# Four-layer trunk: attention, short convolution, gated delta rule and feed-forward blocks

A Trainium2 kernel in Tile, and a series of changes to it. Each change is traced through the code, then its result is given.

The kernel keeps the activations `x` in SBUF as eight blocks of 128 features by 256 tokens and runs four layers, each a mixer (`moba`, `sconv` or `gdn`) followed by `ffn`. Operands are split into a high and a low F32R part, and TensorE adds three products per weight tile into PSUM banks tagged "mm", while the norms and attention scores use banks tagged "sm", with four slots for each tag. `Stream` loads the weight chunks in packing order, converts them ahead of use and hands them out through `take`. `Weave` interleaves side steps such as `Norm.steps` and `gate` with the main products by a model of time, which fixes the order in which instructions are traced. TensorE keeps that order under `tc.manual_schedule`, and Tile derives the semaphores and slot releases from it.

## The inputs

The reference program's inputs, by name, type and shape:

~~~text
x: float32 [1, 256, 1024]
mix_norm: float32 [4, 1024]
ffn_norm: float32 [4, 1024]
final_norm: float32 [1024]
moba_w_qkv: float32 [2, 1024, 3072]
moba_w_o: float32 [2, 1024, 1024]
sconv_w_in: float32 [1, 1024, 3072]
sconv_conv: float32 [1, 3, 1024]
sconv_w_out: float32 [1, 1024, 1024]
gdn_w_in: float32 [1, 1024, 4112]
gdn_conv: float32 [1, 4, 3072]
gdn_a_log: float32 [1, 8]
gdn_dt_bias: float32 [1, 8]
gdn_norm: float32 [1, 128]
gdn_w_o: float32 [1, 1024, 1024]
ffn_w_up: float32 [4, 1024, 5632]
ffn_conv: float32 [4, 3, 5632]
ffn_w_down: float32 [4, 2816, 1024]
~~~

## The kernel

This version passes the check below. Parts that the changes do not touch are left out, as marked.

~~~python
from contextlib import ExitStack
import numpy as np
import concourse.bass as bass
import concourse.tile as tile
from concourse import mybir
from concourse._compat import with_exitstack
F32 = mybir.dt.float32
F32R = mybir.dt.float32r
AF = mybir.ActivationFunctionType
ALU = mybir.AluOpType
PSUM = bass.MemoryType.PSUM
P = 128
D = 1024
T = 256
DEPTH = 4
KB = D // P
H = 8
FFN = 2816
FB = FFN // P
EPS = 1e-6
CH = 8
CW = CH * P
N_MOBA, N_SCONV, N_GDN = 2, 1, 1
G_H = 4
BLK = 16
NB = 6
GDN_FILL = "q0 q1 q2 q3 q4 q5 q6 q7 v0 z0 v1 v2 v3 z1 z2 z3"
PRIO = (1, 0)
WARM = 5
OUT = [slice(0, 1), slice(1, 3), slice(3, 5), slice(5, 7), slice(7, 8)]
TILE = 0.327
LAG = 1.75
L_HEAD, L_SOFTMAX, L_TURN, L_MIX, L_READY = 3.5, 9.0, 1.0, 2.5, 0.5
L_QK, L_V, L_LEN, L_SYS, L_BLOCKS, L_JOIN, L_XI, L_PM, L_OUT = 6.0, 6.0, 1.0, 0.5, 6.0, 13.0, 1.0, 2.5, 1.0
PV_MIX = 0
PV_FFN = PV_MIX + DEPTH * KB
PV_FIN = PV_FFN + DEPTH * KB
PV_SC = PV_FIN + KB
PV_GC = PV_SC + 3 * KB
PV_FC = PV_GC + 4 * 3 * KB
PV_GN = PV_FC + DEPTH * 3 * 2 * FB
PV_N = PV_GN + 1
C_ID = 0
C_ONE = C_ID + P
C_BASE = C_ONE + P
C_TRI = C_BASE + 3 * P
C_NEG = C_TRI + P
C_BD = C_NEG + P
C_LV = C_BD + P
C_UP = C_LV + P
C_EO = C_UP + P
C_ST = C_EO + 2
C_N = C_ST + 2 * H
def constants():
    i = np.arange(P)
    c = np.zeros((P, C_N), np.float32)
    c[:, C_ID:C_ID + P] = np.eye(P)
    c[:, C_ONE:C_ONE + P] = 1.0
    dist0 = i[:, None] - i[None, :]
    dist1 = P + i[:, None] - np.arange(2 * P)[None, :]
    base = np.concatenate([dist0, dist1], 1).astype(np.float32)
    c[:, C_BASE:C_BASE + 3 * P] = np.where(base >= 0, base, 1e33)
    c[:, C_TRI:C_TRI + P] = i[:, None] <= i[None, :]
    c[:, C_NEG:C_NEG + P] = np.where(i[None, :] >= i[:, None], 0.0, -1e30)
    c[:, C_ST:C_ST + 2 * H] = i[:, None] % (2 * H) == np.arange(2 * H)[None, :]
    b = i // BLK
    c[:, C_BD:C_BD + P] = b[:, None] // 2 == b[None, :] // 2
    lower = (b[:, None] == b[None, :] + 1) & (b[:, None] % 2 == 1)
    c[:, C_LV:C_LV + P] = np.where(lower, -1.0, 0.0)
    c[:, C_UP:C_UP + P] = lower.T
    c[:, C_EO:C_EO + 2] = b[:, None] % 2 == np.arange(2)[None, :]
    return c
def plan(n_k, *cuts):
    return [(g, ks) for groups, cut in cuts for ks in (range(cut), range(cut, n_k)) for g in groups if ks]
PAIRS = [(n, n + 1) for n in range(0, KB, 2)]
PLAN_ALL = plan(KB, (PAIRS, KB))
PLAN_HALVES = plan(KB, (PAIRS, KB // 2))
PLAN_DOWN = plan(FB, (PAIRS[:2], FB - 5), (PAIRS[2:3], FB), ([(KB - 2,), (KB - 1,)], FB))
QK_GROUPS = [(0, 1)] + [(h,) for h in range(2, H)]
class Stream:
    RAW, AHEAD, FINE = 4, 5, 4
    def __init__(self, nc, pool, dram, n):
        self.nc, self.pool, self.dram, self.n = nc, pool, dram, n
        self.raw, self.parts = {}, {}
        self.loaded = self.split = self.piece = 0
        self.at = 0
        self.later = []
    def pieces(self, c):
        n = 2 if c < self.FINE else 1
        return [slice(i * CW // n, (i + 1) * CW // n) for i in range(n)]
    def load_piece(self):
        c = self.loaded
        if c < self.n:
            if self.piece == 0:
                self.raw[c] = self.pool.tile([P, CW], F32, name="wraw", bufs=self.RAW)
            s = self.pieces(c)[self.piece]
            self.nc.sync.dma_start(out=self.raw[c][:, s], in_=self.dram[c][:, s])
            self.piece += 1
            if self.piece == len(self.pieces(c)):
                self.loaded, self.piece = c + 1, 0
                if c >= 8 and self.later:
                    out, src = self.later.pop(0)
                    self.nc.sync.dma_start(out=out, in_=src)
    def load(self):
        c = self.loaded
        while self.loaded == c and c < self.n:
            self.load_piece()
    def convert(self):
        c = self.split
        if c < self.n:
# ... lines 111 to 113 left out
            hi = self.pool.tile([P, CW], F32R, name="whi", bufs=self.AHEAD + 1)
            lo = self.pool.tile([P, CW], F32R, name="wlo", bufs=self.AHEAD + 1)
# ... lines 116 to 120 left out
            self.load()
    def take(self, n=1):
        c, o = divmod(self.at, CH)
        if o == 0:
            self.parts.pop(c - 1, None)
            while self.split < min(self.n, c + self.AHEAD):
                self.convert()
        self.at += n
        hi, lo = self.parts[c]
        s = slice(o * P, (o + n) * P)
        return hi[:, s], lo[:, s]
class Weave:
    def __init__(self):
        self.t, self.done, self.steps = 0.0, {}, []
    def set(self, name, lag=0.0):
        self.done[name] = self.t + lag
    def add(self, step):
        self.steps.append([self.t, step])
    def due(self, at):
        return max((self.done.get(n, 1e9) for n in at), default=self.t) if isinstance(at, tuple) else at
    def pump(self):
        while True:
            step = next((s for s in self.steps if self.due(s[0]) <= self.t), None)
            if step is None:
                return
            try:
                cost, wait = next(step[1])
                self.t += cost
                step[0] = wait if isinstance(wait, tuple) else self.t + wait
            except StopIteration:
                self.steps.remove(step)
    def until(self, at):
        while self.due(at) > self.t:
            self.t = min([self.due(at)] + [self.due(s[0]) for s in self.steps])
            assert self.t < 1e9, (at, [s[0] for s in self.steps])
            self.pump()
    def run(self, fill):
        for f in fill:
            if isinstance(f, tuple):
                self.until(f)
            else:
                self.t += f
            self.pump()
        while self.steps:
            self.until(min(self.due(s[0]) for s in self.steps))
            self.pump()
@with_exitstack
def trunk(ctx: ExitStack, tc: tile.TileContext, xT, wstream, pvec, cst, wba, hv, out):
    nc = tc.nc
    V, S, G = nc.vector, nc.scalar, nc.gpsimd
    keep = ctx.enter_context(tc.tile_pool(name="keep", bufs=1))
    wpool = ctx.enter_context(tc.tile_pool(name="wpool", bufs=1))
    psum = ctx.enter_context(tc.tile_pool(name="psum", bufs=1, space=PSUM))
    tmp = ctx.enter_context(tc.tile_pool(name="tmp", bufs=2))
    x = keep.tile([P, KB, T], F32, name="x")
    xht = keep.tile([P, KB, T], F32R, name="xh")
    xlt = keep.tile([P, KB, T], F32R, name="xl")
    xh, xl = [[z[:, k, :] for k in range(KB)] for z in (xht, xlt)]
    pv = keep.tile([P, PV_N], F32, name="pv")
    cs = keep.tile([P, C_N], F32, name="cs")
    xg = []
    half8 = keep.tile([P, 2, 8], F32, name="half8")
    V.memset(half8[:, 0], -0.5)
    V.memset(half8[:, 1], 0.5)
    warm = keep.tile([P, 8], F32, name="warm")
# ... lines 186 to 195 left out
        def matmul(self, *a, **k):
            self.last = nc.tensor.matmul(*a, **k)
        def transpose(self, *a, **k):
            self.last = nc.tensor.transpose(*a, **k)
    PE = Tensor()
    idle = keep.tile([P, T], F32, name="idle")
    V.memset(idle, 0.0)
    for _ in range(WARM):
        PE.matmul(psum.tile([P, 512], F32, name="sm", bufs=4)[:, :T], lhsT=idle[:, :P], rhs=idle,
                  start=True, stop=True)
    def after(inst):
        tc.add_manual_dep(inst.ins, PE.last.ins.name, mybir.DependencyInfo(
            mybir.DependencyClass.NoSync, mybir.DependencyReason.SCHED_ONLY), reason="a DMA's latency")
# ... lines 209 to 211 left out
    def bank(tag, bufs=4):
        return psum.tile([P, 512], F32, name=tag, bufs=bufs)
    def col(c):
        return pv[:, c:c + 1]
    sums = []
    def feed(n, gain, square=True):
        xn = x[:, n, :]
        if gain is not None:
            S.activation(xh[n], xn, AF.Copy, scale=col(gain + n))
            V.scalar_tensor_tensor(xl[n], xn, col(gain + n), xh[n].bitcast(F32),
                                   op0=ALU.mult, op1=ALU.subtract)
        if square:
            squares(n, KB - 1 if gain is None else KB)
        if gain is None:
            S.activation(xg[0][:, n, :], xn, AF.Copy, scale=col(PV_FIN + n))
    def squares(n, apart=KB):
        if n == 0:
            sums.clear()
        sq = tmp.tile([P, T], F32, name="sq", bufs=5)
        S.activation(sq, x[:, n, :], AF.Square)
        if 0 < n < apart:
            G.tensor_add(sums[0], sums[0], sq)
        else:
            sums.append(sq)
    wv = Weave()
    ctx.enter_context(tc.manual_schedule(engines={mybir.EngineType.PE}))
    class Norm:
        def steps(self, copy=True):
            wv.done.pop("norm", None)
            if not sums:
                for n in range(KB):
                    squares(n)
            ps = bank("sm")
            for i, sq in enumerate(sums):
                for j in range(2):
                    PE.matmul(ps[:, j:j + 1], lhsT=sq[:, j * P:(j + 1) * P], rhs=ones[:, 0:1],
                              start=(i == 0 and j == 0), stop=(i == len(sums) - 1), skip_group_check=True)
            ms = tmp.tile([P, 2], F32, name="ms")
            V.tensor_scalar(ms, ps[:, 0:2], 1.0 / D, EPS, op0=ALU.mult, op1=ALU.add)
            self.rt = tmp.tile([P, 2], F32, name="rt")
            G.tensor_tensor(self.rt, ms, half8[:, 0, 0:2], op=ALU.pow)
            yield 0.3, 1.5 * LAG
            pb = bank("sm")
            for j in range(2):
                PE.matmul(pb[:, j * P:(j + 1) * P], lhsT=self.rt[:, j:j + 1].to_broadcast([P, P]), rhs=ident,
                          start=True, stop=True)
            self.rb = pb[:, :T]
            if copy:
                self.rb = tmp.tile([P, T], F32, name="rb")
                S.copy(self.rb, pb[:, :T])
            self.rb2 = self.rb.unsqueeze(1).to_broadcast([P, 2, T])
            wv.set("norm")
            yield 0.45, 0
    def product(ps, n, rh, rl):
        for k in range(n):
            wh, wl = ws.take()
            PE.matmul(ps, lhsT=wh, rhs=rh[k], start=(k == 0), stop=False, skip_group_check=True)
            PE.matmul(ps, lhsT=wh, rhs=rl[k], start=False, stop=False, skip_group_check=True)
            PE.matmul(ps, lhsT=wl, rhs=rh[k], start=False, stop=(k == n - 1), skip_group_check=True)
            yield TILE
    def products(pss, ks, n, rh, rl, width=2):
        for k in ks:
            for ps in pss:
                for g in range(width):
                    wh, wl = ws.take()
                    po = ps[:, g * T:(g + 1) * T]
                    first, last = k == 0 and g == 0, k == n - 1
                    PE.matmul(po, lhsT=wh, rhs=rh[k], start=first, stop=False, skip_group_check=True)
                    PE.matmul(po, lhsT=wh, rhs=rl[k], start=False, stop=False, skip_group_check=True)
                    PE.matmul(po, lhsT=wl, rhs=rh[k], start=False, stop=last, skip_group_check=True)
                yield width * TILE
    def pairs(z):
        return z.rearrange("p (g t) -> p g t", g=2)
    def residual(n_k, rh, rl, gain, order, needs=None):
        pss = {}
        for blocks, ks in order:
            n, w = blocks[0], len(blocks)
            if needs:
                yield needs[ks.start]
            if ks.start == 0:
                pss[n] = bank("mm")
            yield from products([pss[n]], ks, n_k, rh, rl, w)
            if ks.stop == n_k:
                xn = x[:, n:n + w, :]
                V.tensor_add(xn, xn, pss.pop(n)[:, :w * T].rearrange("p (g t) -> p g t", g=w))
                for n in blocks:
                    feed(n, gain)
    def split(dst_h, dst_l, src):
        S.copy(dst_h, src)
        V.tensor_sub(dst_l, src, dst_h.bitcast(F32))
    def conv(y, u, taps):
        S.activation(y, u, AF.Copy, scale=col(taps[0]))
        for d, c in enumerate(taps[1:], 1):
            V.scalar_tensor_tensor(y[:, d:], u[:, :T - d], col(c), y[:, d:], op0=ALU.mult, op1=ALU.add)
    def ffn(l, gain):
        base = PV_FC + l * 3 * 2 * FB
        nm = Norm()
        with tc.tile_pool(name=f"ffn{l}", bufs=1) as pool:
            ah = pool.tile([P, FB, T], F32R, name="ah")
            al = pool.tile([P, FB, T], F32R, name="al")
            def gate(j, ps):
                yield 0, ("norm",)
                u = pool.tile([P, 2, T], F32, name="u", bufs=2)
                V.tensor_mul(u, pairs(ps), nm.rb2)
                y = pool.tile([P, 2, T], F32, name="y", bufs=2)
                for g in range(2):
                    conv(y[:, g, :], u[:, g, :],
                         [base + k * 2 * FB + g * FB + j for k in (2, 1, 0)])
                S.activation(y[:, 0, :], y[:, 0, :], AF.Silu)
                a = pool.tile([P, T], F32, name="a", bufs=2)
                V.tensor_mul(a, y[:, 0, :], y[:, 1, :])
                split(ah[:, j, :], al[:, j, :], a)
            def fill():
                for j in range(FB):
                    ps = bank("mm")
                    yield from products([ps], range(KB), KB, xh, xl)
                    if j == 0:
                        wv.add(nm.steps())
                    wv.add(gate(j, ps))
                yield from residual(FB, [ah[:, j, :] for j in range(FB)], [al[:, j, :] for j in range(FB)],
                                    gain, PLAN_DOWN)
            wv.run(fill())
    def moba(gain):
        scale = P ** -0.5
        nm = Norm()
        with tc.tile_pool(name="moba", bufs=1) as pool:
            rq = pool.tile([P, 2, T], F32, name="rq")
            pT = pool.tile([P, H, 3, P], F32, name="pT")
            v = pool.tile([P, 2, D], F32, name="v")
            oh = pool.tile([P, H, T], F32R, name="oh")
            ol = pool.tile([P, H, T], F32R, name="ol")
            rows = (slice(0, P), slice(P, 3 * P))
            def head(h, ps):
                yield 0, ("norm",)
                if h == 0:
                    V.tensor_scalar(rq[:, 0, :], nm.rb, -scale, None, op0=ALU.mult)
                    V.tensor_copy(rq[:, 1, :], nm.rb)
                qk = pool.tile([P, 2, T], F32, name="qk", bufs=2)
                V.tensor_mul(qk, pairs(ps), rq)
                nb = pool.tile([P, 3 * P], F32, name="nb", bufs=2)
                S.mul(nb, cs[:, C_BASE:C_BASE + 3 * P], 2.0 ** -(h + 1))
                yield 0, L_HEAD
                sc = bank("sm")
                PE.matmul(sc[:, :P], lhsT=qk[:, 0, :P], rhs=qk[:, 1, :P], start=True, stop=True)
                PE.matmul(sc[:, P:3 * P], lhsT=qk[:, 0, P:], rhs=qk[:, 1, :], start=True, stop=True)
                p = pool.tile([P, 3 * P], F32, name="p", bufs=2)
                st = pool.tile([P, 6], F32, name="st", bufs=2)
                for i, s in enumerate(rows):
                    V.tensor_tensor_reduce(out=p[:, s], in0=sc[:, s], in1=nb[:, s], scale=1.0, scalar=3e38,
                                           op0=ALU.add, op1=ALU.min, accum_out=st[:, i:i + 1])
                    S.activation(p[:, s], p[:, s], AF.Exp, bias=st[:, i:i + 1], scale=-1.0,
                                 accum_out=st[:, 2 + i:3 + i])
                V.reciprocal(st[:, 4:6], st[:, 2:4])
                for i, s in enumerate(rows):
                    V.tensor_scalar(p[:, s], p[:, s], st[:, 4 + i:5 + i], None, op0=ALU.mult)
                yield 0.65, L_SOFTMAX
                pt = bank("sm")
                for i in range(3):
                    PE.transpose(pt[:, i * P:(i + 1) * P], p[:, i * P:(i + 1) * P], ident)
                S.copy(pT[:, h].rearrange("p a b -> p (a b)"), pt[:, :3 * P])
                wv.set(f"p{h}", L_TURN)
                yield 0.16, 0
            def mix(half, pss):
                for t in range(2):
                    S.activation(v[:, t, half * 512:(half + 1) * 512], pss[t], AF.Copy, scale=nm.rt[:, t:t + 1])
                yield 0, L_MIX
                for h in range(4 * half, 4 * half + 4):
                    yield 0, (f"p{h}",)
                    po = bank("sm")
                    hs = slice(h * P, (h + 1) * P)
                    PE.matmul(po[:, :T], lhsT=v[:, 0, hs], rhs=pT[:, h, 0:2, :], start=True, stop=False)
                    PE.matmul(po[:, P:T], lhsT=v[:, 1, hs], rhs=pT[:, h, 2, :], start=False, stop=True)
                    split(oh[:, h, :], ol[:, h, :], po[:, :T])
                    yield 0.65, 0
                wv.set(f"o{half}", L_READY)
            def fill():
                for n in list(wv.done):
                    if n != "norm":
                        wv.done.pop(n)
                for hs in QK_GROUPS:
                    pss = [bank("mm") for _ in hs]
                    yield from products(pss, range(KB), KB, xh, xl)
                    if hs[0] == 0:
                        wv.add(nm.steps())
                    for h, ps in zip(hs, pss):
                        wv.add(head(h, ps))
                for half in range(2):
                    pss = [bank("mm") for _ in range(2)]
                    for k in range(KB):
                        wh, wl = ws.take(4)
                        for t in range(2):
                            th, tl = xh[k][:, t * P:(t + 1) * P], xl[k][:, t * P:(t + 1) * P]
                            PE.matmul(pss[t], lhsT=th, rhs=wh, start=(k == 0), stop=False)
                            PE.matmul(pss[t], lhsT=tl, rhs=wh, start=False, stop=False)
                            PE.matmul(pss[t], lhsT=th, rhs=wl, start=False, stop=(k == KB - 1))
                        yield 4 * TILE
                    wv.add(mix(half, pss))
                yield from residual(H, [oh[:, h, :] for h in range(H)], [ol[:, h, :] for h in range(H)], gain,
                                    PLAN_HALVES, {0: ("o0",), KB // 2: ("o1",)})
            wv.run(fill())
    def sconv(gain):
        nm = Norm()
        with tc.tile_pool(name="sconv", bufs=1) as pool:
            r2 = pool.tile([P, T], F32, name="r2")
            yh = pool.tile([P, KB, T], F32R, name="yh")
            yl = pool.tile([P, KB, T], F32R, name="yl")
            def gate(j, pcx, pb):
                yield 0, ("norm",)
                if j == 0:
                    V.tensor_mul(r2, nm.rb, nm.rb)
                c = pool.tile([P, T], F32, name="c", bufs=2)
                V.tensor_mul(c, pcx[:, :T], r2)
                V.tensor_mul(c, c, pcx[:, T:])
                y = pool.tile([P, T], F32, name="y", bufs=2)
                conv(y, c, [PV_SC + k * KB + j for k in (2, 1, 0)])
                V.tensor_mul(y, y, nm.rb)
                V.tensor_mul(y, y, pb[:, :T])
                split(yh[:, j, :], yl[:, j, :], y)
            def fill():
                for j in range(KB):
                    pcx, pb = bank("mm"), bank("mm")
                    yield from products([pcx], range(KB), KB, xh, xl)
                    if j == 0:
                        wv.add(nm.steps())
                    yield from product(pb[:, :T], KB, xh, xl)
                    wv.add(gate(j, pcx, pb))
                yield from residual(KB, [yh[:, j, :] for j in range(KB)], [yl[:, j, :] for j in range(KB)], gain,
                                    PLAN_ALL)
            wv.run(fill())
    def gdn(gain):
        nm = Norm()
        NS = 2 * G_H
        with tc.tile_pool(name="gdn", bufs=1) as pool, \
                tc.tile_pool(name="gdn_dram", bufs=2, space=bass.MemoryType.DRAM) as dram:
            wb = pool.tile([P, KB, 2 * H], F32, name="wb")
            hp = pool.tile([P, 2 * H], F32, name="hp")
            nc.sync.dma_start(out=wb, in_=wba)
            nc.sync.dma_start(out=hp, in_=hv)
            ws2 = pool.tile([P, KB, 4 * H], F32R, name="ws2")
            S.copy(ws2[:, :, :2 * H], wb)
            V.tensor_sub(ws2[:, :, 2 * H:], wb, ws2[:, :, :2 * H].bitcast(F32))
            bt = pool.tile([P, 2, H], F32, name="bt")
            g = pool.tile([P, 2, H], F32, name="g")
            gc = pool.tile([P, 3, H], F32, name="gc")
            dl = pool.tile([P, H], F32, name="dl")
            eg = pool.tile([P, H], F32, name="eg")
            neg = pool.tile([P, H], F32, name="neg")
            yh, yl = {}, {}
            def big(dt=F32):
                return pool.tile([P, NS, P], dt, name="big", bufs=NB)
            def taps(q, h):
                return [PV_GC + k * 3 * KB + q * KB + h for k in (3, 2, 1, 0)]
            def gates():
                e = pool.tile([P, 2, H], F32, name="e")
                ea = pool.tile([P, H], F32, name="ea")
                pg = bank("sm")
                for k in range(KB):
                    PE.matmul(pg[:4 * H, :T], lhsT=ws2[:, k, :], rhs=xh[k], start=(k == 0), stop=False)
                    PE.matmul(pg[:4 * H, :T], lhsT=ws2[:, k, :], rhs=xl[k], start=False, stop=(k == KB - 1))
                yield 1.75, ("norm",)
                gs = pool.tile([4 * H, T], F32, name="gs")
                S.copy(gs, pg[:4 * H, :T])
                yield 0, LAG
                pba = bank("sm")
                for t in range(2):
                    PE.matmul(pba[:, t * 16:(t + 1) * 16], lhsT=gs[:, t * P:(t + 1) * P],
                              rhs=cs[:4 * H, C_ST:C_ST + 2 * H], start=True, stop=True)
                for t in range(2):
                    V.tensor_scalar(bt[:, t, :], pba[:, t * 16:t * 16 + H], nm.rt[:, t:t + 1], None, op0=ALU.mult)
                    V.scalar_tensor_tensor(g[:, t, :], pba[:, t * 16 + H:t * 16 + 16], nm.rt[:, t:t + 1], hp[:, H:],
                                           op0=ALU.mult, op1=ALU.add)
                yield 0.1, 0
                S.activation(bt, bt, AF.Exp, scale=-1.0)
                S.activation(e, g, AF.Abs)
                S.activation(e, e, AF.Exp, scale=-1.0)
                S.activation(ea, hp[:, :H], AF.Exp)
                S.activation(e, e, AF.Ln, bias=1.0)
                V.tensor_scalar(bt, bt, 1.0, None, op0=ALU.add)
                V.reciprocal(bt, bt)
                V.scalar_tensor_tensor(g, g, 0.0, e, op0=ALU.max, op1=ALU.add)
                V.scalar_tensor_tensor(g, g, -1.0, ea.unsqueeze(1).to_broadcast([P, 2, H]),
                                       op0=ALU.mult, op1=ALU.mult)
                yield 0, 5 * LAG
                pg = bank("sm")
                PE.matmul(pg[:, 0:2 * H], lhsT=tri, rhs=g.rearrange("p a b -> p (a b)"), start=True, stop=False,
                          skip_group_check=True)
                PE.matmul(pg[:, 2 * H:3 * H], lhsT=ones, rhs=g[:, 0, :], start=False, stop=True,
                          skip_group_check=True)
                V.tensor_copy(gc.rearrange("p a b -> p (a b)"), pg[:, :3 * H])
                V.tensor_sub(dl, gc[:, 2, :], gc[:, 0, :])
# ... lines 502 to 509 left out
                def __init__(self, h0):
                    self.h0, self.y = h0, []
# ... lines 512 to 527 left out
            def queries_keys(h, ps):
                yield 0, ("norm",)
                u = pool.tile([P, 2, T], F32, name="u", bufs=4)
                V.tensor_mul(u, pairs(ps), nm.rb2)
                y = pool.tile([P, 2, T], F32, name="yqk", bufs=H)
                for q in range(2):
                    conv(y[:, q, :], u[:, q, :], taps(q, h))
                yield 0, (f"d{G_H}",)
                S.activation(y, y, AF.Silu)
                halves[h // G_H].y.append(y)
                wv.set(f"q{h}", L_QK)
            def lengths(s):
                s.kt = pool.tile([P, G_H, P], F32, name="kt", bufs=2)
                s.rn = pool.tile([P, 2, NS], F32, name="rn", bufs=2)
                sj = pool.tile([P, 2, NS], F32, name="sj", bufs=2)
                sw = pool.tile([P, G_H], F32, name="sw", bufs=2)
                sm = pool.tile([P, 2, NS], F32, name="sums", bufs=2)
                for a in range(G_H):
# ... lines 546 to 551 left out
                    for i in range(4):
                        q, t = divmod(i, 2)
                        m = 2 * a + t
                        jk = pool.tile([P, P], F32, name="jk", bufs=1)
# ... lines 556 to 562 left out
                s.sk = pool.tile([P, NS], F32, name="sk", bufs=2)
# ... lines 564 to 569 left out
            def systems(s):
                s.aq = pool.tile([P, NS, 2, P], F32, name="aq", bufs=2)
# ... lines 572 to 587 left out
                d1 = dram.tile([NS * row], F32, name="d1")
# ... lines 589 to 595 left out
            def invert(s):
                nb, d1 = P // BLK, s.d1
                bl = pool.tile([NS * nb, BLK, BLK], F32, name="bl", bufs=1)
# ... lines 599 to 602 left out
                xb = pool.tile([NS * nb, BLK, BLK], F32, name="xb", bufs=1)
                xm = pool.tile([NS * nb, BLK, BLK], F32, name="xm", bufs=1)
# ... lines 605 to 613 left out
                d2 = dram.tile([NS, nb, BLK, BLK], F32, name="d2")
                nc.sync.dma_start(out=d2.rearrange("m b j i -> (m b) j i"), in_=xb)
                xc = pool.tile([P, NS, BLK], F32, name="xc", bufs=1)
                with nc.allow_non_contiguous_dma(reason="16 values of a block's row"):
                    nc.sync.dma_start(out=xc, in_=d2.rearrange("m b j i -> (b j) m i"))
                s.xt32 = pool.tile([P, NS, 2, BLK], F32, name="xt32", bufs=2)
# ... lines 620 to 622 left out
            def turn(s):
                s.xi32 = pool.tile([P, NS, 2 * BLK], F32, name="xi32", bufs=2)
                V.transpose(s.xi32.rearrange("p m i -> p (m i)"), s.xt32.rearrange("p m e i -> p (m e i)"))
            def join16(s):
# ... lines 627 to 648 left out
                s.xt, s.xi = big(), pool.tile([P // 2, NS, P // 2], F32, name="xi", bufs=2)
# ... lines 650 to 658 left out
            def join_half(s, n, starts, lower, xi, xt):
# ... lines 660 to 666 left out
                pm = pool.tile([P, NS, n], F32, name="m4", bufs=6)
# ... lines 668 to 682 left out
            def values(h, ps):
# ... lines 684 to 687 left out
                u = pool.tile([P, 2, T], F32, name="u", bufs=4)
                V.tensor_mul(u, pairs(ps), nm.rb2)
                y = pool.tile([P, 2, T], F32, name="u", bufs=4)
# ... lines 691 to 706 left out
            def solve(s, t):
                pw = bank("sm")
                for a in range(G_H):
                    PE.matmul(pw[:, a * P:(a + 1) * P], lhsT=s.xt[:, 2 * a + t, :], rhs=s.r[:, t, a, :],
                              start=True, stop=True)
                w = pool.tile([P, G_H, P], F32, name="m4", bufs=6)
                S.copy(w.rearrange("p a i -> p (a i)"), pw)
                return w
            def scores(s, t, w):
                po = bank("sm")
                for a in range(G_H):
                    PE.matmul(po[:, a * P:(a + 1) * P], lhsT=s.aq[:, 2 * a + t, 0, :], rhs=w[:, a, :],
                              start=True, stop=True)
                return po
            def finish(s, t, o):
                if t == 0:
                    s.og = big().rearrange("p (a t) i -> p a t i", t=2)
                jk = pool.tile([P, P], F32, name="jk", bufs=1)
                f = pool.tile([P, 2, G_H], F32, name="f", bufs=2)
# ... lines 726 to 732 left out
                on = pool.tile([P, G_H, P], F32, name="m4", bufs=6)
# ... lines 734 to 742 left out
            def half(s):
                yield from lengths(s)
                yield 0, L_SYS
                yield from systems(s)
                yield from invert(s)
                yield from join16(s)
                yield from join_half(s, 32, (0, 64), (0,), lambda r, m: s.xi32[r, m, :],
                                     lambda r, m: s.xt32[r, m].rearrange("p e i -> p (e i)"))
                yield from join_half(s, 64, (0,), (), lambda r, m: s.xi[:, m, :], lambda r, m: s.xt[r, m, r])
                yield 0, (f"v{s.h0}", f"v{s.h0 + 2}")
                w = solve(s, 0)
                yield 0.87, LAG
                pst = bank("sm")
                for a in range(G_H):
                    PE.matmul(pst[:, a * P:(a + 1) * P], lhsT=s.kt[:, a, :], rhs=w[:, a, :], start=True, stop=True)
                st = pool.tile([P, G_H, P], F32, name="m4", bufs=6)
                S.copy(st.rearrange("p a i -> p (a i)"), pst)
                po = scores(s, 0, w)
                yield 1.74, LAG / 2
                wv.add(finish(s, 0, po.rearrange("p (a i) -> p a i", a=G_H)))
                ps = bank("sm")
                for a in range(G_H):
                    PE.matmul(ps[:, a * P:(a + 1) * P], lhsT=s.y[a][:, 1, P:], rhs=st[:, a, :],
                              start=True, stop=True)
                for a in range(G_H):
                    h = s.h0 + a
                    V.scalar_tensor_tensor(s.r[:, 1, a, :], ps[:, a * P:(a + 1) * P], neg[:, h:h + 1],
                                           s.r[:, 1, a, :], op0=ALU.mult, op1=ALU.add)
                pq = bank("sm")
                for a in range(G_H):
                    PE.matmul(pq[:, a * P:(a + 1) * P], lhsT=s.y[a][:, 0, P:], rhs=st[:, a, :],
                              start=True, stop=True)
                qs = pool.tile([P, G_H, P], F32, name="m4", bufs=6)
                V.tensor_mul(qs, pq.rearrange("p (a i) -> p a i", a=G_H),
                             eg[:, s.h0:s.h0 + G_H].unsqueeze(2).to_broadcast([P, G_H, P]))
                yield 1.74, LAG
                w = solve(s, 1)
                yield 0.87, LAG
                po = scores(s, 1, w)
                V.tensor_add(qs, qs, po.rearrange("p (a i) -> p a i", a=G_H))
                yield 0.87, LAG
                yield from finish(s, 1, qs)
                for h in range(s.h0, s.h0 + G_H, 2):
                    yield 0, (f"z{h}", f"f{s.h0}")
                    output(h)
                wv.set(f"o{s.h0 // G_H}", L_OUT)
            zs = {}
            def gate(h, ps):
                yield 0, ("norm",)
                z = zs[h] = pool.tile([P, 2, T], F32, name="z", bufs=4)
                V.tensor_mul(z, pairs(ps), nm.rb2)
                S.activation(z, z, AF.Silu)
                wv.set(f"z{h}")
            def output(h):
                n, a = divmod(h, G_H)
                if a == 0:
                    yh[n], yl[n] = [big(F32R).rearrange("p (a t) i -> p a (t i)", t=2) for _ in range(2)]
                    for b in range(G_H):
                        yhs[h + b], yls[h + b] = yh[n][:, b, :], yl[n][:, b, :]
                z = zs.pop(h)
                o2 = halves[n].og[:, a:a + 2].rearrange("p a t i -> p a (t i)")
                V.scalar_tensor_tensor(z, o2, col(PV_GN), z, op0=ALU.mult, op1=ALU.mult)
                split(yh[n][:, a:a + 2, :], yl[n][:, a:a + 2, :], z)
            halves = [Half(0), Half(G_H)]
            yhs, yls = {}, {}
            def fill():
                for n in list(wv.done):
                    if n != "norm":
                        wv.done.pop(n)
                for job in GDN_FILL.split():
                    ps = bank("mm")
                    yield from products([ps], range(KB), KB, xh, xl)
                    if job == "q0":
                        wv.add(nm.steps())
                        wv.add(gates())
                        for n in PRIO:
                            wv.add(half(halves[n]))
                    n = int(job[1:])
                    wv.add({"q": queries_keys, "v": values, "z": gate}[job[0]](n if job[0] == "q" else 2 * n, ps))
                yield from residual(KB, yhs, yls, gain, PLAN_HALVES, {0: ("o0",), KB // 2: ("o1",)})
            wv.run(fill())
    for n in range(KB):
        feed(n, PV_MIX, square=False)
    subs = []
    for l in range(DEPTH):
        kind = l % 3
        subs.append((lambda g, l=l, kind=kind: moba(g) if kind == 0 else sconv(g) if kind == 1
                     else gdn(g), PV_FFN + l * KB))
        subs.append((lambda g, l=l: ffn(l, g), PV_MIX + (l + 1) * KB if l + 1 < DEPTH else None))
    for f, g in subs:
        if g is None:
            fin = ctx.enter_context(tc.tile_pool(name="fin", bufs=1))
            xg.append(fin.tile([P, KB, T], F32, name="xg"))
        f(g)
    nm = Norm()
    wv.add(nm.steps(copy=False))
    wv.run([])
    for i, n in enumerate(OUT):
        o = xg[0][:, n, :]
        V.tensor_mul(o, o, nm.rb.unsqueeze(1).to_broadcast([P, n.stop - n.start, T]))
        (nc.scalar if i % 2 else nc.sync).dma_start(out=out[:, n], in_=o)
def tiles(w, cols):
    k = w.shape[0] // P
    t = w.reshape(k, P, w.shape[1] // P, P).transpose(2, 0, 1, 3)
    return t[np.asarray(cols)].reshape(-1, P, P)
def turns(t, n, g):
    return t.reshape(-1, g, n, P, P).transpose(0, 2, 1, 3, 4)
def planned(w, order):
    t = tiles(w, range(KB)).reshape(KB, -1, P, P)
    return np.concatenate([t[list(g), ks.start:ks.stop].swapaxes(0, 1).reshape(-1, P, P) for g, ks in order])
def pack(t):
    return t.reshape(-1, CH, P, P).transpose(0, 2, 1, 3).reshape(-1, P, CW)
def layout(a):
    a = {k: np.asarray(v) for k, v in a.items()}
    parts = []
    n_of = [0, 0, 0]
    for l in range(DEPTH):
# ... lines 860 to 862 left out
        if kind == 0:
            w = a["moba_w_qkv"][j]
            qk = [turns(tiles(w, [c for h in hs for c in (h, H + h)]), KB, 2 * len(hs)) for hs in QK_GROUPS]
            parts.append(pack(np.concatenate([t.reshape(-1, P, P) for t in qk])))
            v = w[:, 2 * D:].reshape(KB, P, 2, 4, P).transpose(2, 0, 3, 1, 4).reshape(-1, P, P)
# ... lines 868 to 898 left out
def kernel(**inputs):
# ... lines 900 to 903 left out
    args = [nc.dram_tensor(n, v.shape, mybir.dt.from_np(v.dtype), kind="ExternalInput").ap()
            for n, v in arrays.items()]
    args.append(nc.dram_tensor("out", (P, KB, T), F32, kind="ExternalOutput").ap())
# ... lines 907 to 912 left out
~~~

## The check

Each version is built for the chip and then run in the instruction-level simulator with its race detector on. The run must end, and the outputs must be finite and agree with the reference within bounds. A version can fail by a data race (a PSUM bank conflict among them), a semaphore race, a deadlock, NaN or inf, wrong values, a read of memory that it has not written, or a refusal by the build. The simulator fills memory that was never written with NaN and refuses most reads of bytes that still belong to an earlier tile. Tile gives a tile its slot at its first write; tiles of one tag take their slots in the order in which the code first writes them, while other ready work may be reordered; a deadlock over slots is found when the kernel is built.

## Change 1, to the kernel above

~~~diff
--- before.py
+++ after.py
@@ -29,6 +29,7 @@
 WARM = 5
 OUT = [slice(0, 1), slice(1, 3), slice(3, 5), slice(5, 7), slice(7, 8)]
 TILE = 0.327
+SCALED = 5
 LAG = 1.75
 L_HEAD, L_SOFTMAX, L_TURN, L_MIX, L_READY = 3.5, 9.0, 1.0, 2.5, 0.5
 L_QK, L_V, L_LEN, L_SYS, L_BLOCKS, L_JOIN, L_XI, L_PM, L_OUT = 6.0, 6.0, 1.0, 0.5, 6.0, 13.0, 1.0, 2.5, 1.0
@@ -280,6 +281,13 @@
                     PE.matmul(po, lhsT=wh, rhs=rl[k], start=False, stop=False, skip_group_check=True)
                     PE.matmul(po, lhsT=wl, rhs=rh[k], start=False, stop=last, skip_group_check=True)
                 yield width * TILE
+    def wide_products(pss, ks, n, rw):
+        for k in ks:
+            for ps in pss:
+                wh, wl = ws.take()
+                PE.matmul(ps, lhsT=wh, rhs=rw[k], start=(k == 0), stop=False, skip_group_check=True)
+                PE.matmul(ps[:, :T], lhsT=wl, rhs=rw[k][:, :T], start=False, stop=(k == n - 1), skip_group_check=True)
+                yield TILE
     def pairs(z):
         return z.rearrange("p (g t) -> p g t", g=2)
     def residual(n_k, rh, rl, gain, order, needs=None):
@@ -296,6 +304,21 @@
                 V.tensor_add(xn, xn, pss.pop(n)[:, :w * T].rearrange("p (g t) -> p g t", g=w))
                 for n in blocks:
                     feed(n, gain)
+    def residual_wide(n_k, rw, gain, order):
+        pss = {}
+        for blocks, ks in order:
+            if ks.start == 0:
+                for n in blocks:
+                    pss[n] = bank("mm")
+            yield from wide_products([pss[n] for n in blocks], ks, n_k, rw)
+            if ks.stop == n_k:
+                for n in blocks:
+                    ps, xn = pss.pop(n), x[:, n, :]
+                    V.tensor_add(xn, xn, ps[:, T:])
+                    V.tensor_add(xn, xn, ps[:, :T])
+                    feed(n, gain)
+    def side_by_side(z):
+        return z.rearrange("p q t -> p (q t)")
     def split(dst_h, dst_l, src):
         S.copy(dst_h, src)
         V.tensor_sub(dst_l, src, dst_h.bitcast(F32))
@@ -307,12 +330,26 @@
         base = PV_FC + l * 3 * 2 * FB
         nm = Norm()
         with tc.tile_pool(name=f"ffn{l}", bufs=1) as pool:
-            ah = pool.tile([P, FB, T], F32R, name="ah")
-            al = pool.tile([P, FB, T], F32R, name="al")
-            def gate(j, ps):
+            aw = pool.tile([P, FB, 2, T], F32R, name="aw")
+            xs = pool.tile([P, KB, 2, T], F32R, name="xs")
+            def scaled():
+                yield 0, ("norm",)
+                for k in range(KB):
+                    t = pool.tile([P, T], F32, name="t", bufs=2)
+                    V.tensor_mul(t, x[:, k, :], nm.rb)
+                    S.activation(xs[:, k, 0, :], t, AF.Copy, scale=col(PV_FFN + l * KB + k))
+                    V.scalar_tensor_tensor(xs[:, k, 1, :], t, col(PV_FFN + l * KB + k), xs[:, k, 0, :].bitcast(F32),
+                                           op0=ALU.mult, op1=ALU.subtract)
+                    yield 0, 1.2
+            def gate(j, pss):
                 yield 0, ("norm",)
                 u = pool.tile([P, 2, T], F32, name="u", bufs=2)
-                V.tensor_mul(u, pairs(ps), nm.rb2)
+                if j < SCALED:
+                    V.tensor_mul(u, pairs(pss[0]), nm.rb2)
+                else:
+                    for g, ps in enumerate(pss):
+                        S.copy(u[:, g, :], ps[:, T:])
+                        V.tensor_add(u[:, g, :], u[:, g, :], ps[:, :T])
                 y = pool.tile([P, 2, T], F32, name="y", bufs=2)
                 for g in range(2):
                     conv(y[:, g, :], u[:, g, :],
@@ -320,16 +357,21 @@
                 S.activation(y[:, 0, :], y[:, 0, :], AF.Silu)
                 a = pool.tile([P, T], F32, name="a", bufs=2)
                 V.tensor_mul(a, y[:, 0, :], y[:, 1, :])
-                split(ah[:, j, :], al[:, j, :], a)
+                split(aw[:, j, 0, :], aw[:, j, 1, :], a)
             def fill():
                 for j in range(FB):
-                    ps = bank("mm")
-                    yield from products([ps], range(KB), KB, xh, xl)
+                    if j < SCALED:
+                        pss = [bank("mm")]
+                        yield from products(pss, range(KB), KB, xh, xl)
+                    else:
+                        pss = [bank("sm" if j % 3 == 2 else "mm") for _ in range(2)]
+                        yield from wide_products(pss, range(KB), KB, [side_by_side(xs[:, k]) for k in range(KB)])
                     if j == 0:
                         wv.add(nm.steps())
-                    wv.add(gate(j, ps))
-                yield from residual(FB, [ah[:, j, :] for j in range(FB)], [al[:, j, :] for j in range(FB)],
-                                    gain, PLAN_DOWN)
+                    wv.add(gate(j, pss))
+                    if j == 0:
+                        wv.add(scaled())
+                yield from residual_wide(FB, [side_by_side(aw[:, j]) for j in range(FB)], gain, PLAN_DOWN)
             wv.run(fill())
     def moba(gain):
         scale = P ** -0.5
@@ -413,8 +455,7 @@
         nm = Norm()
         with tc.tile_pool(name="sconv", bufs=1) as pool:
             r2 = pool.tile([P, T], F32, name="r2")
-            yh = pool.tile([P, KB, T], F32R, name="yh")
-            yl = pool.tile([P, KB, T], F32R, name="yl")
+            yw = pool.tile([P, KB, 2, T], F32R, name="yw")
             def gate(j, pcx, pb):
                 yield 0, ("norm",)
                 if j == 0:
@@ -426,7 +467,7 @@
                 conv(y, c, [PV_SC + k * KB + j for k in (2, 1, 0)])
                 V.tensor_mul(y, y, nm.rb)
                 V.tensor_mul(y, y, pb[:, :T])
-                split(yh[:, j, :], yl[:, j, :], y)
+                split(yw[:, j, 0, :], yw[:, j, 1, :], y)
             def fill():
                 for j in range(KB):
                     pcx, pb = bank("mm"), bank("mm")
@@ -435,8 +476,7 @@
                         wv.add(nm.steps())
                     yield from product(pb[:, :T], KB, xh, xl)
                     wv.add(gate(j, pcx, pb))
-                yield from residual(KB, [yh[:, j, :] for j in range(KB)], [yl[:, j, :] for j in range(KB)], gain,
-                                    PLAN_ALL)
+                yield from residual_wide(KB, [side_by_side(yw[:, j]) for j in range(KB)], gain, PLAN_ALL)
             wv.run(fill())
     def gdn(gain):
         nm = Norm()
~~~

The change computes the later gate/up products of `ffn` from a pre-normalised `xs`, and moves the `ffn` and `sconv` down projections to `wide_products`, with high and low halves side by side in one bank per block. Two things are to be checked: whether `scaled` writes every slice of `xs` before `wide_products` reads it, and whether the "mm" and "sm" slots cover the banks `ffn` and `residual_wide` hold open.

`fill` adds `nm.steps()`, `gate` and `scaled()` after j 0, and j 1 to 4 then make 4 x 8 = 32 yields of 0.654. The first yield lets `Norm` run to `yield 0.3, 1.5 * LAG`; its second part is due 2.625 later, which the sixth yield passes, and it sets "norm". `scaled` writes k 0 there and one more k per `yield 0, 1.2`, that is on every second yield, so k 7 is written at yield 20. `wide_products` reads `xs` only after yield 32, and Tile makes each read wait for the write traced before it.

`bank` has four "mm" and four "sm" slots. From j 5 each j opens two, in "sm" for 5, 8, ... 20. From j 1 on, each `gate` is traced at the following first yield, so two neighbours hold at most four. `PLAN_DOWN` opens blocks 0 to 3, closes them with `range(17, 22)`, then runs 4 and 5, 6, 7; `PLAN_ALL` opens two at a time. The banks of the last j, 21 in `ffn` and 7 in `sconv`, are freed by reads that need only matmuls already issued, so no slot wait closes on itself.

Verdict: it passes the check.

Result: the version passed the check.

## Change 2, on top of change 1

~~~diff
--- before.py
+++ after.py
@@ -29,7 +29,6 @@
 WARM = 5
 OUT = [slice(0, 1), slice(1, 3), slice(3, 5), slice(5, 7), slice(7, 8)]
 TILE = 0.327
-SCALED = 5
 LAG = 1.75
 L_HEAD, L_SOFTMAX, L_TURN, L_MIX, L_READY = 3.5, 9.0, 1.0, 2.5, 0.5
 L_QK, L_V, L_LEN, L_SYS, L_BLOCKS, L_JOIN, L_XI, L_PM, L_OUT = 6.0, 6.0, 1.0, 0.5, 6.0, 13.0, 1.0, 2.5, 1.0
@@ -331,25 +330,10 @@
         nm = Norm()
         with tc.tile_pool(name=f"ffn{l}", bufs=1) as pool:
             aw = pool.tile([P, FB, 2, T], F32R, name="aw")
-            xs = pool.tile([P, KB, 2, T], F32R, name="xs")
-            def scaled():
-                yield 0, ("norm",)
-                for k in range(KB):
-                    t = pool.tile([P, T], F32, name="t", bufs=2)
-                    V.tensor_mul(t, x[:, k, :], nm.rb)
-                    S.activation(xs[:, k, 0, :], t, AF.Copy, scale=col(PV_FFN + l * KB + k))
-                    V.scalar_tensor_tensor(xs[:, k, 1, :], t, col(PV_FFN + l * KB + k), xs[:, k, 0, :].bitcast(F32),
-                                           op0=ALU.mult, op1=ALU.subtract)
-                    yield 0, 1.2
-            def gate(j, pss):
+            def gate(j, ps):
                 yield 0, ("norm",)
                 u = pool.tile([P, 2, T], F32, name="u", bufs=2)
-                if j < SCALED:
-                    V.tensor_mul(u, pairs(pss[0]), nm.rb2)
-                else:
-                    for g, ps in enumerate(pss):
-                        S.copy(u[:, g, :], ps[:, T:])
-                        V.tensor_add(u[:, g, :], u[:, g, :], ps[:, :T])
+                V.tensor_mul(u, pairs(ps), nm.rb2)
                 y = pool.tile([P, 2, T], F32, name="y", bufs=2)
                 for g in range(2):
                     conv(y[:, g, :], u[:, g, :],
@@ -360,17 +344,11 @@
                 split(aw[:, j, 0, :], aw[:, j, 1, :], a)
             def fill():
                 for j in range(FB):
-                    if j < SCALED:
-                        pss = [bank("mm")]
-                        yield from products(pss, range(KB), KB, xh, xl)
-                    else:
-                        pss = [bank("sm" if j % 3 == 2 else "mm") for _ in range(2)]
-                        yield from wide_products(pss, range(KB), KB, [side_by_side(xs[:, k]) for k in range(KB)])
+                    ps = bank("mm")
+                    yield from products([ps], range(KB), KB, xh, xl)
                     if j == 0:
                         wv.add(nm.steps())
-                    wv.add(gate(j, pss))
-                    if j == 0:
-                        wv.add(scaled())
+                    wv.add(gate(j, ps))
                 yield from residual_wide(FB, [side_by_side(aw[:, j]) for j in range(FB)], gain, PLAN_DOWN)
             wv.run(fill())
     def moba(gain):
~~~

The change removes `SCALED`, `xs` and `scaled`, so that every gate/up product of `ffn` again uses `products` on `xh` and `xl`, while the down projection keeps `residual_wide` on `aw`. Two things are to be checked: whether `gate` applies `nm.rb2` to every `j` and frees its "mm" bank before `residual_wide` needs it, and whether no remaining code depends on the removed names.

`gate(j, ps)` waits on `("norm",)` and runs `V.tensor_mul(u, pairs(ps), nm.rb2)` with no branch, so all 22 values of j are scaled once; `xh` and `xl` hold x times the gain without the norm. `nm.steps()` is added ahead of the first `gate` and pops the old "norm", so j 0 waits for the new one. That multiply is the only reader of the bank. `gate` of j 21 is traced at the first yield of `residual_wide`. `PLAN_DOWN` then holds blocks 0 to 3 open, four banks in four "mm" slots, and the multiplies that free the slots need only matmuls ahead on TensorE. Blocks 0 to 3 are read and closed after `range(17, 22)`, before block 4 opens.

`SCALED`, `xs` and `scaled` were used only inside `ffn`, and each use goes with them. `wide_products` and `side_by_side` stay defined. `aw[:, 21]` is written at that first yield, while `range(17, 22)` starts 17 x 4 = 68 yields in, so every operand is written before it is read.

Verdict: it passes the check.

Result: the version passed the check.

## Change 3, on top of change 2

~~~diff
--- before.py
+++ after.py
@@ -289,23 +289,11 @@
                 yield TILE
     def pairs(z):
         return z.rearrange("p (g t) -> p g t", g=2)
-    def residual(n_k, rh, rl, gain, order, needs=None):
+    def residual(n_k, rw, gain, order, needs=None):
         pss = {}
         for blocks, ks in order:
-            n, w = blocks[0], len(blocks)
             if needs:
                 yield needs[ks.start]
-            if ks.start == 0:
-                pss[n] = bank("mm")
-            yield from products([pss[n]], ks, n_k, rh, rl, w)
-            if ks.stop == n_k:
-                xn = x[:, n:n + w, :]
-                V.tensor_add(xn, xn, pss.pop(n)[:, :w * T].rearrange("p (g t) -> p g t", g=w))
-                for n in blocks:
-                    feed(n, gain)
-    def residual_wide(n_k, rw, gain, order):
-        pss = {}
-        for blocks, ks in order:
             if ks.start == 0:
                 for n in blocks:
                     pss[n] = bank("mm")
@@ -349,7 +337,7 @@
                     if j == 0:
                         wv.add(nm.steps())
                     wv.add(gate(j, ps))
-                yield from residual_wide(FB, [side_by_side(aw[:, j]) for j in range(FB)], gain, PLAN_DOWN)
+                yield from residual(FB, [side_by_side(aw[:, j]) for j in range(FB)], gain, PLAN_DOWN)
             wv.run(fill())
     def moba(gain):
         scale = P ** -0.5
@@ -358,8 +346,7 @@
             rq = pool.tile([P, 2, T], F32, name="rq")
             pT = pool.tile([P, H, 3, P], F32, name="pT")
             v = pool.tile([P, 2, D], F32, name="v")
-            oh = pool.tile([P, H, T], F32R, name="oh")
-            ol = pool.tile([P, H, T], F32R, name="ol")
+            ow = pool.tile([P, H, 2, T], F32R, name="ow")
             rows = (slice(0, P), slice(P, 3 * P))
             def head(h, ps):
                 yield 0, ("norm",)
@@ -401,7 +388,7 @@
                     hs = slice(h * P, (h + 1) * P)
                     PE.matmul(po[:, :T], lhsT=v[:, 0, hs], rhs=pT[:, h, 0:2, :], start=True, stop=False)
                     PE.matmul(po[:, P:T], lhsT=v[:, 1, hs], rhs=pT[:, h, 2, :], start=False, stop=True)
-                    split(oh[:, h, :], ol[:, h, :], po[:, :T])
+                    split(ow[:, h, 0, :], ow[:, h, 1, :], po[:, :T])
                     yield 0.65, 0
                 wv.set(f"o{half}", L_READY)
             def fill():
@@ -426,8 +413,7 @@
                             PE.matmul(pss[t], lhsT=th, rhs=wl, start=False, stop=(k == KB - 1))
                         yield 4 * TILE
                     wv.add(mix(half, pss))
-                yield from residual(H, [oh[:, h, :] for h in range(H)], [ol[:, h, :] for h in range(H)], gain,
-                                    PLAN_HALVES, {0: ("o0",), KB // 2: ("o1",)})
+                yield from residual(H, [side_by_side(ow[:, h]) for h in range(H)], gain, PLAN_HALVES, {0: ("o0",), KB // 2: ("o1",)})
             wv.run(fill())
     def sconv(gain):
         nm = Norm()
@@ -454,7 +440,7 @@
                         wv.add(nm.steps())
                     yield from product(pb[:, :T], KB, xh, xl)
                     wv.add(gate(j, pcx, pb))
-                yield from residual_wide(KB, [side_by_side(yw[:, j]) for j in range(KB)], gain, PLAN_ALL)
+                yield from residual(KB, [side_by_side(yw[:, j]) for j in range(KB)], gain, PLAN_ALL)
             wv.run(fill())
     def gdn(gain):
         nm = Norm()
@@ -474,7 +460,7 @@
             dl = pool.tile([P, H], F32, name="dl")
             eg = pool.tile([P, H], F32, name="eg")
             neg = pool.tile([P, H], F32, name="neg")
-            yh, yl = {}, {}
+            yw = {}
             def big(dt=F32):
                 return pool.tile([P, NS, P], dt, name="big", bufs=NB)
             def taps(q, h):
@@ -814,15 +800,15 @@
             def output(h):
                 n, a = divmod(h, G_H)
                 if a == 0:
-                    yh[n], yl[n] = [big(F32R).rearrange("p (a t) i -> p a (t i)", t=2) for _ in range(2)]
+                    yw[n] = [big(F32R).rearrange("p (a q t) i -> p a q (t i)", q=2, t=2) for _ in range(2)]
                     for b in range(G_H):
-                        yhs[h + b], yls[h + b] = yh[n][:, b, :], yl[n][:, b, :]
+                        yws[h + b] = side_by_side(yw[n][b // 2][:, b % 2])
                 z = zs.pop(h)
                 o2 = halves[n].og[:, a:a + 2].rearrange("p a t i -> p a (t i)")
                 V.scalar_tensor_tensor(z, o2, col(PV_GN), z, op0=ALU.mult, op1=ALU.mult)
-                split(yh[n][:, a:a + 2, :], yl[n][:, a:a + 2, :], z)
+                split(yw[n][a // 2][:, :, 0, :], yw[n][a // 2][:, :, 1, :], z)
             halves = [Half(0), Half(G_H)]
-            yhs, yls = {}, {}
+            yws = {}
             def fill():
                 for n in list(wv.done):
                     if n != "norm":
@@ -837,7 +823,7 @@
                             wv.add(half(halves[n]))
                     n = int(job[1:])
                     wv.add({"q": queries_keys, "v": values, "z": gate}[job[0]](n if job[0] == "q" else 2 * n, ps))
-                yield from residual(KB, yhs, yls, gain, PLAN_HALVES, {0: ("o0",), KB // 2: ("o1",)})
+                yield from residual(KB, yws, gain, PLAN_HALVES, {0: ("o0",), KB // 2: ("o1",)})
             wv.run(fill())
     for n in range(KB):
         feed(n, PV_MIX, square=False)
~~~

The change merges `residual_wide` into `residual`, and gives `moba` and `gdn` operands with high and low halves side by side, in `ow` and `yw`. Two things are to be checked: whether the views of `yw` written by `split` match those in `yws` within the "big" slots, and whether the four "mm" slots hold every accumulator that `residual` keeps open under `PLAN_HALVES`.

`big(F32R)` holds 8 x 128 values per partition, and the rearrangement views them as two heads, two parts q and 256 columns. `split` fills q 0 and q 1 for heads a and a + 1 of `yw[n][a // 2]`; `yws[h + b]` takes `yw[n][b // 2][:, b % 2]`, the same head with its parts in 512 columns. Each half still takes two "big" tiles, so views and slots agree.

`PLAN_HALVES` lists four pairs with `range(4)`, then the same four with `range(4, 8)`. `residual` now opens one bank per block, so eight accumulators must be live, where `bank` gives "mm" `bufs=4`. Layer 0 runs `moba` and meets this first.

Blocks 0 to 3 take all four slots. Block 4's first matmul, in the third entry, waits for a fifth. Block 0 is released by `V.tensor_add(xn, xn, ps[:, :T])` under `if ks.stop == n_k`, which needs the matmuls of the fifth entry. TensorE is under `tc.manual_schedule`, so these stand behind block 4's blocked matmul. The circle is closed, and the six "whi" and four "wraw" slots back up behind it.

Verdict: it deadlocks.

Result: the version deadlocked.

~~~text
DeadlockException: Deadlock detected!
Tile mm_1103 (needed by I-1111, InstMatmult from kernel.py::197) is waiting for a slot of tag 'mm' (without tag= or offset=, a tile's tag is its name) of pool 'psum' (bufs=4); all of that tag's slots are held by mm_1035, mm_1036, mm_1079, mm_1080.
Tile whi_1151 (needed by I-1153, InstTensorCopy from kernel.py::117) is waiting for a slot of tag 'whi' (without tag= or offset=, a tile's tag is its name) of pool 'wpool' (bufs=6); all of that tag's slots are held by whi_1015, whi_1037, whi_1081, whi_1105, whi_1129, whi_997.
Tile wraw_1155 (needed by I-1156, InstDMACopy from kernel.py::97) is waiting for a slot of tag 'wraw' (without tag= or offset=, a tile's tag is its name) of pool 'wpool' (bufs=4); all of that tag's slots are held by wraw_1041, wraw_1085, wraw_1109, wraw_1133.
[cut]
~~~
